# A change to a kernel

A Trainium2 kernel in raw Bass. Each change is traced through the code before it is run; then its result is given, and at the end why.

## The inputs

From the reference program:

~~~python
D_MODEL = 1024
BATCH = 1
SEQ = 256
DEPTH = 1
MIX_WIDTH = 256
CONV_K = 3
GMLP_GROUPS = 4
GMLP_CHUNK = 128
HEAD_DIM = 64
SB_HEADS = MIX_WIDTH // HEAD_DIM
FOX_HEADS = MIX_WIDTH // HEAD_DIM
Q_BLOCK = 128
N_BRANCH = 4
FFN_HIDDEN = -(-8 * D_MODEL // (3 * 256)) * 256
EPS = 1e-6
IN_SPLIT_SIZES = (MIX_WIDTH, MIX_WIDTH, MIX_WIDTH, 2 * MIX_WIDTH, MIX_WIDTH, MIX_WIDTH, MIX_WIDTH,
                  MIX_WIDTH, MIX_WIDTH, MIX_WIDTH, FOX_HEADS, N_BRANCH * D_MODEL)
N_IN = sum(IN_SPLIT_SIZES)
GRID_W = 64
CTX_LEN = 256
N_HEADS = 8
HEAD_DIM_2 = D_MODEL // 16
QK_W = N_HEADS * 2 * HEAD_DIM_2
V_W = N_HEADS * 2 * HEAD_DIM_2
ATTN_SCALE = HEAD_DIM_2 ** -0.5
ROT_FREQS = HEAD_DIM_2 // 4
ROPE_BASE = 10000.0
LAMBDA_STD = 0.1
F_GROUPS = 4
F_GROUP_DIM = D_MODEL // 8
F_W = F_GROUPS * F_GROUP_DIM
Q_OFF = 0
K_OFF = Q_OFF + QK_W
V_OFF = K_OFF + QK_W
F_OFF = V_OFF + V_W
GA_OFF = F_OFF + F_W
GF_OFF = GA_OFF + D_MODEL
PROJ_W = GF_OFF + D_MODEL
N_GROUPS = 4
def setup_inputs(seed=0):
    out = dict(first_inputs(seed))
    for name, value in second_inputs(seed + 1).items():
        if name != "x":
            out[name + "_2"] = value
    return out
def setup_inputs(seed=0):
    import zlib
    import numpy as np
    out = dict(_drawn_inputs(seed))
    spreads = {}
    factors = {'gmlp_ln_g': 5.027,
     'gmlp_ln_b': 8.0,
     'fox_q_norm_g': 7.164,
     'fox_k_norm_g': 6.886,
     'b_mod_2': 3.91,
     'norm1_g_2': 8.0,
     'norm2_g_2': 7.775,
     'lam_q1_2': 64.0,
     'lam_k1_2': 64.0,
     'lam_q2_2': 6.037,
     'lam_k2_2': 5.57,
     'subln_g_2': 8.0,
     'b_router_group_2': 8.0,
     'b_router_expert_2': 8.0,
     'final_g_2': 8.15}
    for name, (base, spread) in spreads.items():
        noise = np.random.default_rng([zlib.crc32(name.encode()), seed]).standard_normal(out[name].shape)
        drawn = base * np.exp(spread * noise) if base else spread * noise
        out[name] = __import__('jax').numpy.asarray(drawn.astype(out[name].dtype))
    for name, factor in factors.items():
        out[name] = (out[name] * factor).astype(out[name].dtype)
    return out
~~~

## The kernel

This version passes the check below. Parts that the changes do not touch are left out, as marked.

~~~python
from contextlib import ExitStack
import numpy as np
import concourse.bass as bass
from concourse import mybir
F32 = mybir.dt.float32
F32R = mybir.dt.float32r
ALU = mybir.AluOpType
ACT = mybir.ActivationFunctionType
AX = mybir.AxisListType
P = 128
D = 1024
SEQ = 256
# ... lines 13 to 30 left out
COL = 512
# ... lines 32 to 64 left out
    parts["cos"] = np.cos(angle.astype(np.float64))
    parts["sin"] = np.sin(angle.astype(np.float64))
    w = 2 * np.pi * np.outer(tok, tok) / SEQ
    dft = np.concatenate([np.cos(w), np.sin(w)], 1) / np.sqrt(SEQ)
    parts["dft_tok"] = dft.reshape(TT, P, 2 * SEQ).transpose(1, 0, 2).reshape(P, -1)
    w = 2 * np.pi * np.outer(i, i) / P
    parts["dft_cos"] = np.cos(w) / np.sqrt(P)
    parts["dft_nsin"] = -np.sin(w) / np.sqrt(P)
    parts["mod_pick"] = (i[:, None] % 32 == np.arange(2)[None, :]) * 1.0
    parts["rev"] = np.tile(np.array([4.0, 3.0, 2.0, 1.0]), (P, 1))
    parts["rev16"] = np.tile(np.arange(16.0, 0.0, -1.0), (P, 1))
    parts["first_slot"] = np.tile(np.arange(NEXP) * WIN, (P, 1))
    parts["group_slot"] = np.tile(np.arange(GROUPS) * GROUP_SLOTS, (P, 1))
    parts["slots"] = np.tile(np.arange(GROUP_SLOTS), (P, 1))
    at, start = {}, 0
    for name, a in parts.items():
        at[name] = (start, a.shape[1])
        start += a.shape[1]
    return np.concatenate(list(parts.values()), 1).astype(np.float32), at
TABLES, TABLE_AT = shape_tables()
RESIDENT = TABLE_AT["slots"][0]
ROWS = {}
for _name, _n in (("norm_mix_g", 8), ("norm_ffn_g", 8), ("norm1_g_2", 8), ("norm2_g_2", 8), ("c_2", 8),
                  ("c_ctx_2", 8), ("b_mod_2", 48), ("w_conv", 6), ("subln_g_2", 1)):
    ROWS[_name] = (sum(n for _, n in ROWS.values()), _n)
N_ROWS = sum(n for _, n in ROWS.values())
def plan_chunks(a):
    def cols(w, start, n=COL):
        return w[:, start:start + n].rearrange("(k p) n -> p k n", p=P)
    w_in, w_ffn, w_in2, w_mod = a["w_in"][0], a["w_ffn_in"][0], a["w_in_2"][0], a["w_mod_2"][0]
    out = [("in", cols(w_in, s, min(COL, GATE_RAW - s))) for s in W_IN_STARTS]
    out += [("gate", cols(w_in, GATE_RAW + COL * i)) for i in range(8)]
    wb = a["w_branch"][0].rearrange("n c d -> (n c) d")
    out += [("branch", cols(wb, COL * h)) for h in range(2)]
    mod = [("mod_T", cols(w_mod, D * part + COL * h)) for part in (0, 1, 3, 4) for h in range(2)]
    out1 = [("out1", cols(a["w_out"][0], COL * h)) for h in range(2)]
    out += [mod[0], mod[1], out1[0], mod[2], mod[3], out1[1]]
    out += [("kc", cols(w_in2, K_OFF + COL * i)) for i in range(2)]
    wo = a["w_ffn_out"][0]
    def ffn(kind, i):
        n = min(COL, FFN - COL * i)
        if kind == "ffn_o":
            return kind, wo[COL * i:COL * i + n, :].rearrange("(k p) n -> p k n", p=P)
        return kind, cols(w_ffn, COL * i + (FFN if kind == "ffn_u" else 0), n)
    out.append(ffn("ffn_g", 0))
    for i in range(FFN_GROUPS):
        out.append(ffn("ffn_u", i))
        if i + 1 < FFN_GROUPS:
            out.append(ffn("ffn_g", i + 1))
        out.append(ffn("ffn_o", i))
        if i < 4:
            out.append(mod[i + 4])
    out += [("vc", cols(w_in2, V_OFF + COL * i)) for i in range(2)]
    for name, start, n in (("q", Q_OFF, 2), ("k", K_OFF, 2), ("v", V_OFF, 2), ("f", F_OFF, 1), ("g2", GA_OFF, 4)):
        out += [(name, cols(w_in2, start + COL * i)) for i in range(n)]
    out.append(("fo", a["w_four_out_2"][0].rearrange("(k p) n -> p k n", p=P)))
    out.append(("mod_g1", cols(w_mod, 2 * D)))
    out += [("ao", cols(a["w_attn_out_2"][0], COL * h)) for h in range(2)]
    out.append(("mod_g1", cols(w_mod, 2 * D + COL)))
    out += [("out2", cols(a["w_out_2"][0], COL * h)) for h in range(2)]
    out += [("mod_g2", cols(w_mod, 5 * D + COL * h)) for h in range(2)]
    return out
def plan_late(a):
    gate, up, down = (a[f"w_exp_{n}_2"][0] for n in ("gate", "up", "down"))
    whole = {}
    for e in range(NEXP):
        whole["gate", e] = gate[e].rearrange("(h p k) n -> p h k n", p=P, k=4)
        whole["up", e] = up[e].rearrange("(h p k) n -> p h k n", p=P, k=4)
        whole["down", e] = down[e].rearrange("(h p k) n -> p h k n", p=P, k=2)
    order = []
    for e in range(NEXP + 1):
        if e < NEXP:
            order += [("gate", e, 0), ("up", e, 0), ("gate", e, 1), ("up", e, 1)]
        if e >= 1:
            order += [("down", e - 1, 0), ("down", e - 1, 1)]
    return whole, order
def plan_units(chunks):
    pieces, units, of_chunk = [], [], []
    for c, (name, src) in enumerate(chunks):
        _, ks, n = src.shape
# ... lines 145 to 151 stand in the diff
            pieces.append(dict(chunk=c, k0=k0, ks=kn, n=n, units=[]))
            for k in range(k0, k0 + kn, per_unit):
                pieces[-1]["units"].append(len(units))
                of_chunk[c].append(len(units))
                units.append(dict(piece=len(pieces) - 1, chunk=c, k0=k, ks=min(per_unit, k0 + kn - k), n=n, maker=maker))
    counts = dict(split=0, dve=0, pool=0, used=0)
    for u, unit in enumerate(units):
        if unit["maker"]:
            unit["split"] = counts["split"]
            unit["lo"] = counts[unit["maker"]]
            counts["split"] += 1
            counts[unit["maker"]] += 1
            if u != of_chunk[unit["chunk"]][-1] and chunks[unit["chunk"]][0] != "branch":
                unit["used"] = counts["used"]
                counts["used"] += 1
    return pieces, units, of_chunk
def block_pair_kernel(nc, a, out):
    chunks = plan_chunks(a)
    pieces, units, units_of = plan_units(chunks)
    index = {}
    for i, (name, _) in enumerate(chunks):
        index.setdefault(name, []).append(i)
    split_units = [u for u, unit in enumerate(units) if unit["maker"]]
    expert_weights, late_order = plan_late(a)
    late_at = {job: f for f, job in enumerate(late_order)}
    ctx = ExitStack()
    with ctx:
        def sb(name, shape, dt=F32):
            return ctx.enter_context(nc.sbuf_tensor(name, shape, dt))
        sems = {}
        def sem(name):
            if name not in sems:
                sems[name] = ctx.enter_context(nc.semaphore(name))
            return sems[name]
        ring = sb("ring", [P, RING * SLOT])
        tables_base = nc.sbuf_base
        tables = sb("tables_sb", [P, RESIDENT])
        x = sb("x_sb", [P, TT, D])
        late_base = nc.sbuf_base
        w_hi = sb("w_hi", [P, UNITS * UNIT], F32R)
        w_lo = sb("w_lo", [P, UNITS * UNIT], F32R)
        acts = sb("acts", [P, 10240], F32R)
        late = nc.alloc_sbuf_tensor_at("late_ring", [P, 9 * SLOT], F32, offset=late_base)
        assert nc.sbuf_base >= late_base + 4 * 9 * SLOT
        arena_base = nc.sbuf_base
        arena = sb("arena", [P, 19456])
        arena_r = nc.alloc_sbuf_tensor_at("arena_rounded", [P, 6144], F32R, offset=arena_base)
        ys_r = nc.alloc_sbuf_tensor_at("ys_rounded", [P, SLOT], F32R, offset=arena_base + 4 * 14336)
        spent = TABLE_AT["strict_neg"][0]
        assert spent + TT * D <= TABLE_AT["mod_pick"][0]
        x_low = nc.alloc_sbuf_tensor_at("x_low", [P, TT, D], F32R, offset=tables_base + 4 * spent)
        feat_cols = sb("feat_cols", [P, N_ROWS])
        late_feats = sb("late_feats", [P, 3, KT])
        lnw = sb("lnw", [P, 2, MIX])
        qk_g = sb("qk_g", [P, 2, HD])
        junk_head = sb("junk_head", [P, P])
        bs = sb("bs", [P, 2, P])
        bf = sb("bf", [P, HEADS1])
        rb = sb("rb", [P, 20])
        modT = sb("modT", [P, 4, KT, 2])
        silu_c = sb("silu_c", [P, KT, 2])
        crowded = sb("crowded", [1, 1], mybir.dt.int32)
        half_root = sb("half_root", [P, 16])
        st = sb("st", [P, 416])
        PG = ctx.enter_context(nc.psum_tensor("gemm_ps", [P, 4, 512], F32))
        PM = ctx.enter_context(nc.psum_tensor("mix_ps", [P, 4, 512], F32))
        def at(start, *dims):
            n = int(np.prod(dims))
            v = arena[:, start:start + n]
            if len(dims) == 1:
                return v
            names = "abcd"[:len(dims)]
            return v.rearrange(f"p ({' '.join(names)}) -> p {' '.join(names)}", **dict(zip(names, dims)))
        def tab(name, *dims):
            s, n = TABLE_AT[name]
            v = tables[:, s:s + n]
            if not dims:
                return v
            names = "abcd"[:len(dims)]
            return v.rearrange(f"p ({' '.join(names)}) -> p {' '.join(names)}", **dict(zip(names, dims)))
# ... lines 232 to 326 left out
        def part(w, u):
            unit = units[u]
            b = unit["split"] % UNITS * UNIT
# ... lines 330 to 360 left out
        def after(u, n=3):
            v = split_units[min(units[u]["split"] + n, len(split_units) - 1)]
            late = units_of[index["mod_g2"][0]][0]
            return min(v, late) if u < late else v
        def make_hi(act, u):
            unit = units[u]
            landed_wait(act, unit["piece"])
            if unit["split"] >= UNITS:
                act.wait_ge(*unit_done(split_units[unit["split"] - UNITS]))
            nc.scalar.activation(part(w_hi, u), raw_unit(u), ACT.Copy).then_inc(hi_made, 1)
        def make_lo(eng, u):
            unit = units[u]
            eng.wait_ge(hi_made, unit["split"] + 1)
            eng.tensor_tensor(part(w_lo, u), raw_unit(u), part(w_hi, u), ALU.subtract).then_inc(lo_made[unit["maker"]], 1)
        step = {}
        n_steps = 0
        for name, n in (("in", 6), ("gate", 8), ("branch", 8), ("mod_a", 2), ("out1a", 1), ("mod_b", 2),
                        ("out1b", 1), ("kc", 2), ("ffn", 16), ("ctx2", 2), ("vc", 2), ("q", 2), ("k", 2), ("v", 2), ("f", 1), ("g2", 4),
# ... lines 379 to 417 left out
        def last_product(i):
# ... lines 419 to 421 left out
            c = index[name].index(i)
# ... lines 423 to 425 left out
            if name == "ffn_o":
                return sem("ffn_made"), c + 1
            steps = {"branch": step["branch"] + 4 * c + 3, "out1": out1_step(c),
                     "fo": step["y"] + 1, "ao": step["y"] + 3 + c}
            of = {"ffn_g": gate_step, "ffn_u": up_step}
            return of_step(of[name](c) if name in of else steps[name] if name in steps else step[name] + c)
        def unit_done(u):
# ... lines 433 to 435 left out
            if chunks[unit["chunk"]][0] == "branch":
                p = step["branch"] + 4 * index["branch"].index(unit["chunk"]) + unit["k0"] // 2
# ... lines 438 to 445 left out
        def _(sp):
# ... lines 447 to 461 left out
            def load_first(c):
                if c == index["ao"][0]:
# ... lines 464 to 466 left out
                elif c == index["ao"][1]:
                    sp.wait_ge(*last_product(index["fo"][0]))
# ... lines 469 to 472 left out
                elif c == index["out2"][0]:
                    sp.wait_ge(*last_product(index["ao"][1]))
                    for slot in after_ao:
                        load_late(FIRST + slot)
                elif c == index["out2"][1]:
# ... lines 478 to 480 left out
                elif c == index["mod_g2"][1]:
                    for o in index["out2"]:
                        sp.wait_ge(*last_product(o))
            for i, q in enumerate(pieces):
                if i >= RING:
                    for u in pieces[i - RING]["units"]:
                        if units[u]["maker"]:
                            sp.wait_ge(lo_made[units[u]["maker"]], units[u]["lo"] + 1)
                        else:
                            sp.wait_ge(*last_product(units[u]["chunk"]))
                src = chunks[q["chunk"]][1][:, q["k0"]:q["k0"] + q["ks"], :]
                sp.dma_start(raw(i), src).then_inc(landed[i % RING], 16)
                if units_of[q["chunk"]][-1] in q["units"]:
                    load_first(q["chunk"])
            for slot in after_out2:
                load_late(FIRST + slot)
            for slot in after_all:
                last_here = [q for i, q in enumerate(pieces) if i % RING == slot - after_all[0]][-1]
                sp.wait_ge(*last_product(last_here["chunk"]))
                load_late(FIRST + slot)
            for f in range(FIRST + LATE_RING, len(late_order)):
                sp.wait_ge(late_used, f - LATE_RING + 1)
                load_late(f)
            sp.wait_ge(sem("crowded_ready"), 1)
            again = sp.value_load(crowded[0:1, 0:1], min_val=0, max_val=1)
            with sp.If(again == 1):
                sp.wait_ge(late_used, len(late_order))
                for i in range(TT * NEXP):
                    e = i % NEXP
                    if i >= 1:
                        sp.wait_ge(sem("rest_down"), i)
                    for h in range(2):
                        sp.dma_start(whole_chunk(0)[:, 4 * h:4 * h + 4, :], expert_weights["gate", e][:, h, :, :]).then_inc(sem("rest_in"), 16)
                        sp.dma_start(whole_chunk(1)[:, 4 * h:4 * h + 4, :], expert_weights["up", e][:, h, :, :]).then_inc(sem("rest_in"), 16)
                    sp.wait_ge(sem("rest_up"), i + 1)
                    for h in range(2):
                        sp.dma_start(whole_down()[:, 2 * h:2 * h + 2, :], expert_weights["down", e][:, h, :, :]).then_inc(sem("rest_in"), 16)
            for t in range(TT):
                sp.wait_ge(sem("out_ready"), t + 1)
                sp.dma_start(out[0, t * P:(t + 1) * P, :], XN3[:, t, :]).then_inc(sem("out_sent"), 16)
            sp.wait_ge(sem("out_sent"), 16 * TT)
        @block.gpsimd
        def _(pool):
            def load(dst, src, name, n=16):
                pool.dma_start(dst, src).then_inc(sem(name), n)
            roots = [0]
            def root(v):
                roots[0] += 1
                pool.wait_ge(sem("var_ready"), roots[0])
                nc.gpsimd.tensor_tensor(v, v, half_root[:, 0:v.shape[1]], ALU.pow).then_inc(sem("root_ready"), 1)
            def norm_roots(name):
                for t in range(TT):
                    j = 2 * NORM[name] + t
                    root(rs[:, j:j + 1])
            pool.memset(half_root[:, :], -0.5).then_inc(sem("exponent"), 1)
            pool.memset(XC[:, :, 0:2], 0.0).then_inc(sem("pad_ready"), 1)
            pool.wait_ge(sem("exponent"), 1)
            norm_roots("x1")
            load(lnw[:, 0, :], a["gmlp_ln_g"].partition_broadcast(P), "small")
            load(lnw[:, 1, :], a["gmlp_ln_b"].partition_broadcast(P), "small")
            load(qk_g[:, 0, :], a["fox_q_norm_g"].partition_broadcast(P), "small")
            load(qk_g[:, 1, :], a["fox_k_norm_g"].partition_broadcast(P), "small")
            for g in range(4):
                h = 64 * (g % 2)
                load(bs[h:h + 64, g // 2, :], a["b_spatial"][0, g:g + 1, :].partition_broadcast(64), "small")
            load(bf[:, :], a["fox_forget_b"].partition_broadcast(P), "small")
            def by_partition(v):
                return v.rearrange("(h p k) -> p h k", p=P, k=4)
            for j in range(2):
                load(late_feats[:, j, :].rearrange("p (h k) -> p h k", h=2), by_partition(a["b_mod_2"][0, (3 + j) * D:(4 + j) * D]), "small")
            load(late_feats[:, 2, :].rearrange("p (h k) -> p h k", h=2), by_partition(a["norm2_g_2"][0]), "small")
            for j, n in enumerate(("lam_q1_2", "lam_k1_2", "lam_q2_2", "lam_k2_2")):
                load(lamv[:, j, :], a[n].partition_broadcast(P), "small2")
            load(rb[:, 0:4], a["b_router_group_2"].partition_broadcast(P), "small2")
            load(rb[:, 4:20], a["b_router_expert_2"].partition_broadcast(P), "small2")
            at_unit = [0]
            def lo_up_to(u):
                while at_unit[0] <= u:
                    if units[at_unit[0]]["maker"] == "pool":
                        make_lo(pool, at_unit[0])
                    at_unit[0] += 1
            def end_of(name, c=-1):
                return units_of[index[name][c]][-1]
            lo_up_to(end_of("in", 2) + 3)
            root(gm[:, 2:4])
            lo_up_to(end_of("in", 5))
            root(fs[:, 40:56])
            lo_up_to(end_of("gate", 6))
            pool.wait_ge(sem("branch_T"), 2)
# ... lines 570 to 578 stand in the diff
            root(ds[:, 32:48])
            pool.wait_ge(sem("heads_rows"), HEADS2 * TT)
            load(BROWS[0:2, :], a["b_mod_2"][0, 2 * D:3 * D].rearrange("(h n) -> h n", n=COL), "gate_bias")
            load(BROWS[2:4, :], a["b_mod_2"][0, 5 * D:6 * D].rearrange("(h n) -> h n", n=COL), "gate_bias")
            load(FINAL, a["final_g_2"].rearrange("(o n) -> o n", o=1).partition_broadcast(P), "late_in")
            for h in range(2):
                load(wr[:, 4 * h:4 * h + 4, 0:4], a["w_router_group_2"][0, h * COL:(h + 1) * COL].rearrange("(p k) n -> p k n", k=4), "late_in")
            for h in range(2):
                load(wr[:, 4 * h:4 * h + 4, 4:20], a["w_router_expert_2"][0, h * COL:(h + 1) * COL].rearrange("(p k) n -> p k n", k=4), "late_in")
            load(IOTA, a["tables"][:, RESIDENT:RESIDENT + GROUP_SLOTS], "late_in")
            lo_up_to(end_of("out2"))
            root(x4_r)
            lo_up_to(len(units) - 1)
            norm_roots("last")
        @block.tensor
        def _(pe):
            mm = nc.tensor.matmul
            def turn(name, src, groups=range(4)):
                j = TURN[name]
                pe.wait_ge(rows_ready, TT * (j + 1))
                for b in groups:
                    for k in (2 * b, 2 * b + 1):
                        for t in range(TT):
                            last = nc.tensor.transpose(turned_to(name, k)[:, t * P:(t + 1) * P], src[:, t, k * P:(k + 1) * P], ident)
                    last.then_inc(turned, 1)
            second_half = []
            def cols_ready(name):
                pe.wait_ge(cols_dve, 2 * TURN[name] + 1)
                second_half.append(2 * TURN[name] + 2)
            def product(c, outs, first=True, final=True, after_unit=()):
                for n, u in enumerate(units_of[c]):
                    product_unit(u, outs, first, final)
                    if n < len(after_unit):
                        after_unit[n]()
            def product_unit(u, outs, first, final):
                unit = units[u]
                if second_half and unit["k0"] + unit["ks"] > 4 and chunks[unit["chunk"]][0] != "fo":
                    pe.wait_ge(cols_dve, max(second_half))
                    second_half.clear()
                pe.wait_ge(hi_made, unit["split"] + 1)
                pe.wait_ge(lo_made[unit["maker"]], unit["lo"] + 1)
                hi, lo = part(w_hi, u), part(w_lo, u)
                at_end = u == units_of[unit["chunk"]][-1]
                for dst, kind, x_of, sel, opens, (s, n) in outs:
                    for j in range(unit["ks"]):
                        k = unit["k0"] + j
                        a_, b_ = first and k == 0 and opens, final and at_end and j == unit["ks"] - 1
                        xh, xl, wh, wl = x_of(0, k), x_of(1, k), hi[:, j, sel], lo[:, j, sel]
                        if kind == "rows":
                            mm(dst, xh, wh, start=a_, stop=False, skip_group_check=True)
                            mm(dst, xh, wl, start=False, stop=False, skip_group_check=True)
                            last = mm(dst, xl, wh, start=False, stop=b_, skip_group_check=True)
                        else:
                            mm(dst, wh, xh, start=a_, stop=False, skip_group_check=True)
                            mm(dst, wh, xl, start=False, stop=False, skip_group_check=True)
                            last = mm(dst, wl, xh, start=False, stop=b_, skip_group_check=True)
                    if at_end and n:
                        last.then_inc(s, n)
                if not at_end:
                    last.then_inc(sem("unit_used"), 1)
            def tokens(r, t, k0=0, src=None):
                v = place[:, r] if src is None else src
                return lambda h, k: v[:, h, k0 + k, t * P:(t + 1) * P]
            def rows(p, x_of, n=COL):
                return [(bank(p, t)[:, 0:n], "rows", x_of(t), slice(0, n), True, (made[p % 2], 1)) for t in range(TT)]
            def four_cols(p, r, tiles=4):
                return [(bank(p, m // 2)[:, m % 2 * SEQ:(m % 2 + 1) * SEQ], "cols", lambda h, k: place[:, r, h, k, :],
                         slice(m * P, (m + 1) * P), m % 2 == 0,
                         (made[p % 2], m % 2 * (2 if tiles == 2 else 1))) for m in range(tiles)]
            pe.wait_ge(sem("tables_in"), 16)
            pe.wait_ge(sem("vec_rows"), 16 * len(ROWS))
            nc.tensor.transpose(PM[:, 0, 0:N_ROWS], VROWS[0:N_ROWS, :], ident[0:N_ROWS, 0:N_ROWS]).then_inc(sem("consts_turned"), 1)
            pe.wait_ge(sem("ws_in"), 16)
            for g in range(4):
                last = nc.tensor.transpose(PM[:, 1, g * P:(g + 1) * P], WS[:, g, :], ident)
            last.then_inc(sem("consts_turned"), 1)
            pe.wait_ge(sem("consts_read"), 2)
            turn("x1", XN)
            cols_ready("x1")
            i = index["in"][0]
# ... lines 659 to 750 left out
            for c in range(8):
                pair_free_wait(pe, step["gate"] + c)
                product(index["gate"][c], rows(step["gate"] + c, lambda t: tokens(0, t)))
                if c in between:
                    between[c]()
            for half in range(2):
                c = index["branch"][half]
                for u in units_of[c]:
# ... lines 759 to 763 left out
                    pe.wait_ge(hi_made, unit["split"] + 1)
                    pe.wait_ge(lo_made[unit["maker"]], unit["lo"] + 1)
# ... lines 766 to 773 left out
            def whole(c):
                held = sorted({units[u]["piece"] for u in units_of[c]})
# ... lines 776 to 783 left out
            def modulation_rows(c):
                p = mod_step(c)
                pair_free_wait(pe, p)
                strips(p, SILU_B, whole(index["mod_T"][c]), range(KT)).then_inc(made[p % 2], 1)
# ... lines 788 to 794 left out
            def out1(half):
                pair_free_wait(pe, out1_step(half))
                product(index["out1"][half], rows(out1_step(half), lambda t: tokens(0, t)))
# ... lines 798 to 804 left out
            out1(0)
# ... lines 806 to 810 left out
            out1(1)
            cols_ready("ctx")
            for c in range(2):
                pair_free_wait(pe, step["kc"] + c)
                product(index["kc"][c], four_cols(step["kc"] + c, 1), after_unit=[lambda: None, lambda: turn("x2", XN)] if c == 1 else ())
# ... lines 816 to 821 left out
            up(index["ffn_g"][0], gate_step(0), 0)
            for c in range(FFN_GROUPS):
                up(index["ffn_u"][c], up_step(c), 0, after_unit=[lambda: modulation_cols(c + 3)] if 1 <= c <= 4 else ())
                if c + 1 < FFN_GROUPS:
                    up(index["ffn_g"][c + 1], gate_step(c + 1), 0)
# ... lines 827 to 835 left out
                product(index["ffn_o"][c], outs, first=(c == 0), final=(c == FFN_GROUPS - 1))
# ... lines 837 to 839 left out
            for c in range(2):
                pair_free_wait(pe, step["vc"] + c)
                product(index["vc"][c], rows(step["vc"] + c, lambda t: tokens(0, t)), after_unit=[lambda: None, lambda: turn("x3", X3_ROWS)] if c == 1 else ())
            cols_ready("x3")
            for c in range(2):
                pair_free_wait(pe, step["q"] + c)
                product(index["q"][c], four_cols(step["q"] + c, 1))
# ... lines 847 to 855 left out
            for c in range(2):
                pair_free_wait(pe, step["k"] + c)
                product(index["k"][c], four_cols(step["k"] + c, 1), after_unit=pieces_between(2 + 2 * c))
            for c in range(2):
                pair_free_wait(pe, step["v"] + c)
                product(index["v"][c], rows(step["v"] + c, lambda t: tokens(1, t)), after_unit=pieces_between(6) if c == 0 else ())
            pair_free_wait(pe, step["f"])
            product(index["f"][0], rows(step["f"], lambda t: tokens(1, t)))
# ... lines 864 to 903 left out
            def fo_unit(i):
                product_unit(units_of[index["fo"][0]][i], fo_outs, True, True)
# ... lines 906 to 908 left out
            for n in range(N + 2):
                if n < N:
# ... lines 911 to 914 left out
                    product_unit(units_of[index["g2"][c]][q], rows(p, lambda t: tokens(1, t)), True, True)
# ... lines 916 to 927 left out
            def mod_rows(name, c, k0=0, k1=KT):
# ... lines 929 to 931 left out
                last = strips(p, SILU_E, whole(index[name][c]), range(k0, k1))
# ... lines 933 to 946 left out
            for half in range(2):
                pair_free_wait(pe, step["y"] + 3 + half)
                product(index["ao"][half], rows(step["y"] + 3 + half, lambda t: tokens(0, t)),
# ... lines 950 to 978 left out
            for half in range(2):
                pair_free_wait(pe, step["out2"] + half)
                product(index["out2"][half], rows(step["out2"] + half, lambda t: tokens(1, t)),
# ... lines 982 to 1141 left out
        def _(act):
# ... lines 1143 to 1149 left out
            def hi_up_to(u):
                while at_unit[0] <= min(u, len(units) - 1):
                    if units[at_unit[0]]["maker"]:
                        make_hi(act, at_unit[0])
                    at_unit[0] += 1
            def hi_for(name, c=-1):
                hi_up_to(after(units_of[index[name][c]][-1]))
# ... lines 1157 to 1271 left out
            hi_for("out1", 0)
# ... lines 1273 to 1276 left out
            hi_for("out1", 1)
            act.wait_ge(sem("x_1"), 4)
            norm_squares("x2", x, JUNK)
            hi_for("kc", 0)
            def take_kc(c):
                p = step["kc"] + c
# ... lines 1283 to 1286 left out
            hi_up_to(units_of[index["kc"][1]][-1])
            cols("x2", 0, TF, scale=lambda k: feat("norm_ffn_g", k))
            hi_for("kc", 1)
            take_kc(1)
            for c in range(6):
                p = gate_step(c)
                if c >= 2:
                    hi_for("ffn_o", c - 2)
                    mod_copy(c + 2)
                hi_for("ffn_g", c)
# ... lines 1297 to 1303 left out
            hi_for("ffn_o", 4)
            hi_for("ffn_o")
# ... lines 1306 to 1314 left out
            hi_for("vc", 0)
            take_v("vc", 0, 0)
            hi_up_to(units_of[index["vc"][1]][-1])
            cols("x3", 1, TF, scale=lambda k: modT[:, 1, k, 0:1], shift=lambda k: modT[:, 0, k, 0:1])
            hi_for("vc", 1)
            take_v("vc", 1, 0)
# ... lines 1321 to 1356 left out
            for n in range(N):
                hi_up_to(after(units_of[index["g2"][n // 4]][n % 4]))
# ... lines 1359 to 1371 left out
            hi_up_to(units_of[index["fo"][0]][-1])
# ... lines 1373 to 1441 left out
        def _(dve):
# ... lines 1443 to 1465 left out
            def lo_up_to(u):
                while at_unit[0] <= min(u, len(units) - 1):
                    if units[at_unit[0]]["maker"] == "dve":
                        make_lo(dve, at_unit[0])
                    at_unit[0] += 1
            def lo_for(name, c=-1):
                lo_up_to(after(units_of[index[name][c]][-1]))
            def split(dst_hi, dst_lo, src, last_sem):
# ... lines 1474 to 1518 left out
            lo_up_to(1)
            dve.wait_ge(sem("consts_read"), 2)
            cols("x1", 0, TF, scale=lambda k: feat("norm_mix_g", k))
            lo_up_to(units_of[1][-1])
# ... lines 1523 to 1534 left out
            split(place[:, 1, 0, 0:2, :], place[:, 1, 1, 0:2, :], CC, "branch_T")
# ... lines 1536 to 1579 left out
            link(V_.tensor_tensor(T1, T1, tab("strict_neg").unsqueeze(1).to_broadcast([P, 4, 384]), ALU.add))
            dve.wait_ge(sem("fox_ln"), 1)
            link(V_.tensor_tensor(fs[:, 0:8], fs[:, 0:8], fs[:, 8:16], ALU.subtract))
            V_.tensor_copy(NLF.rearrange("p t h n -> p (t h) n"), fs[:, 0:8].unsqueeze(2).to_broadcast([P, 8, P])).then_inc(sem("fox_f"), 1)
            dve.wait_ge(sem("stick_c"), 1)
            V_.tensor_tensor(T1, T1, PM[:, :, 0:384], ALU.subtract).then_inc(sem("stick_logw"), 1)
            dve.wait_ge(sem("spatial_mix"), 1)
            dve.wait_ge(freed[(p + 1) % 2], 2)
            m4 = PM[:, 1, :].rearrange("p (j t n) -> p j t n", j=2, t=TT)
            mixed = XC[:, :, 0:SEQ]
            y4 = mixed.rearrange("p j (t n) -> p j t n", t=TT)
            for j in range(2):
                ins = V_.tensor_tensor(y4[:, j], m4[:, j], bs[:, j, :].unsqueeze(1).to_broadcast([P, TT, P]), ALU.add)
                if j == 0:
                    link(ins)
                else:
                    ins.then_inc(sem("spatial_read"), 1)
            dve.wait_ge(sem("spatial_read"), 1)
            link(V_.tensor_tensor(U, mixed, U, ALU.mult))
            split(place[:, 1, 0, 2:4, :], place[:, 1, 1, 2:4, :], U, "branch_T")
            dve.wait_ge(sem("stick_o"), 1)
            o = PM[:, 0, :].rearrange("p (j q) -> p j q", j=2)
            split(place[:, 1, 0, 4:6, :], place[:, 1, 1, 4:6, :], o, "branch_T")
            dve.wait_ge(sem("branch_T"), 3)
            V_.nop().then_inc(sem("stick_o_read"), 1)
            dve.wait_ge(sem("fox_s"), 1)
            mx = fs[:, 16:24]
            link(V_.tensor_reduce(mx[:, 0:4], PM[:, :, 0:P], AX.X, ALU.max))
            link(V_.tensor_reduce(mx[:, 4:8], PM[:, :, P:384], AX.X, ALU.max))
            nF = fs[:, 60:68]
            link(V_.tensor_copy(nF, PM[:, 0, 384:392]))
            link(V_.tensor_tensor(mx, mx, nF, ALU.subtract))
            link(V_.tensor_tensor(fs[:, 24:32], mx, nF, ALU.add))
            V_.tensor_scalar(fs[:, 24:32], fs[:, 24:32], -1.0, None, ALU.mult).then_inc(sem("fox_max"), 1)
            dve.wait_ge(sem("fox_e"), 8)
            link(V_.reciprocal(fs[:, 32:40], fs[:, 32:40]))
            link(V_.tensor_tensor(T2[:, :, 0:P], T2[:, :, 0:P], fs[:, 32:36].unsqueeze(2).to_broadcast([P, 4, P]), ALU.mult))
            V_.tensor_tensor(T2[:, :, P:384], T2[:, :, P:384], fs[:, 36:40].unsqueeze(2).to_broadcast([P, 4, 2 * P]), ALU.mult).then_inc(sem("fox_p"), 1)
            dve.wait_ge(sem("fox_p_turned"), 1)
            V_.tensor_copy(T3, PM[:, :, 0:384]).then_inc(sem("fox_pT"), 1)
            dve.wait_ge(sem("fox_o"), 1)
            split(place[:, 1, 0, 6:8, :], place[:, 1, 1, 6:8, :], o, "branch_T")
            link(V_.memset(SILU_B, 0.0))
            dve.wait_ge(sem("silu_c"), 1)
            V_.tensor_copy(SILU_B[:, :, 0:2], silu_c[:, :, :]).then_inc(sem("silu_B"), 1)
            for half in range(2):
                for n in range(4):
                    p = step["branch"] + 4 * half + n
                    for t in range(TT):
                        pair_wait(dve, p, t)
                        if (half, n, t) == (0, 0, 0):
                            dve.wait_ge(freed[(step["gate"] + 7) % 2], 2 * ((step["gate"] + 7) // 2 + 1))
                            dve.wait_ge(freed[(step["gate"] + 6) % 2], 2 * ((step["gate"] + 6) // 2 + 1))
                        g = sg(2 * n + half, t)
                        m = XN[:, t, half * COL:(half + 1) * COL]
                        if n == 0:
                            V_.tensor_tensor(m, g, bank(p, t), ALU.mult).then_inc(freed[p % 2], 1)
                        else:
                            tmp = TMP[:, t, :]
                            V_.tensor_tensor(tmp, g, bank(p, t), ALU.mult).then_inc(freed[p % 2], 1)
                            dve.wait_ge(freed[p % 2], 2 * (p // 2) + t + 1)
                            ins = V_.tensor_tensor(m, m, tmp, ALU.add)
                            if half == 1 and n == 3:
                                ins.then_inc(rows_ready, 1)
                            else:
                                link(ins)
            cols("merged", 0, TF)
            modulation(0)
            modulation(1)
            norm_rows("ctx", CTX, CTX, True)
            def add_out1(half):
                p = out1_step(half)
                for t in range(TT):
                    pair_wait(dve, p, t)
                    xs = x[:, t, half * COL:(half + 1) * COL]
                    V_.tensor_tensor(xs, xs, bank(p, t), ALU.add).then_inc(sem("x_1"), 1)
                    dve.wait_ge(sem("x_1"), 2 * half + t + 1)
                    V_.nop().then_inc(freed[p % 2], 1)
            add_out1(0)
            modulation(2)
# ... lines 1660 to 1667 stand in the diff
            def hidden(p, buf, dst, tiles, done):
                for b in range(tiles // 2):
                    pair_wait(dve, p, b)
                    V_.tensor_tensor(buf[:, 2 * b:2 * b + 2, :], buf[:, 2 * b:2 * b + 2, :],
                                     bank(p, b).rearrange("p (j q) -> p j q", j=2), ALU.mult).then_inc(freed[p % 2], 1 if tiles == 4 else 2)
                dve.wait_ge(freed[p % 2], 2 * (p // 2 + 1))
                split(dst[:, 0, 0:tiles, :], dst[:, 1, 0:tiles, :], buf[:, 0:tiles, :], done)
            for c in range(FFN_GROUPS):
                lo_for("ffn_u", c)
                dve.wait_ge(sem("silu_done"), 2 * c + (2 if c < FFN_GROUPS - 1 else 1))
                if c >= 2:
                    dve.wait_ge(sem("ffn_made"), c - 1)
                if 1 <= c <= 4:
                    modulation(c + 3)
                hidden(up_step(c), SILU[:, c % 2], hidden_at(1)[:, c % 2],
                       4 if c < FFN_GROUPS - 1 else 2, "ffn_hidden")
            lo_for("ffn_o")
            cols("ctx2", 0, TF_C, scale=lambda k: modT[:, 1, k, 1:2], shift=lambda k: modT[:, 0, k, 1:2])
            dve.wait_ge(sem("small2"), 16 * 6)
            for j in range(2):
                link(V_.tensor_tensor(lamv[:, 2 * j, :], lamv[:, 2 * j, :], lamv[:, 2 * j + 1, :], ALU.mult))
                V_.tensor_reduce(ds[:, j:j + 1], lamv[:, 2 * j, :], AX.X, ALU.add).then_inc(sem("lam_sums"), 1)
            dve.wait_ge(sem("lam_exp"), 1)
            link(V_.tensor_tensor(ds[:, 4:5], ds[:, 2:3], ds[:, 3:4], ALU.subtract))
# ... lines 1692 to 1697 stand in the diff
                    xs = x[:, t, half * COL:(half + 1) * COL]
# ... lines 1699 to 1704 stand in the diff
                raw, rot = RAW[:, j % 2, :, :], ROT[:, j % 2, :, :]
                dve.wait_ge(sem("rope_raw"), j + 1)
                dve.wait_ge(sem("rope_rot"), j + 1)
                link(V_.tensor_tensor(rot, PM[:, j % 2, :].rearrange("p (a q) -> p a q", a=2),
                                      tab("sin").unsqueeze(1).to_broadcast([P, 2, SEQ]), ALU.mult))
                link(V_.tensor_tensor(dst, raw, tab("cos").unsqueeze(1).to_broadcast([P, 2, SEQ]), ALU.mult))
                V_.tensor_tensor(dst, dst, rot, ALU.add).then_inc(sem("rope_done"), 1)
                dve.wait_ge(sem("rope_done"), j + 1)
            V_.nop().then_inc(sem("kv_ready"), 4)
            for g in range(4):
                dve.wait_ge(sem("four_2"), g + 1)
                split(four[:, 0, g, :], four[:, 1, g, :], PM[:, 2 + g % 2, 0:SEQ], "four_B")
            N = HEADS2 * TT
            for n in range(N):
                nm = ds[:, 16 + 2 * (n % 2):18 + 2 * (n % 2)]
                sums = ds[:, 20 + 2 * (n % 2):22 + 2 * (n % 2)]
                dve.wait_ge(sem("scores"), n + 1)
                link(V_.tensor_reduce(ds[:, 8:10], PM[:, 0:2, :], AX.X, ALU.max))
                V_.tensor_scalar(nm, ds[:, 8:10], -HD ** -0.5, None, ALU.mult).then_inc(sem("nmax"), 1)
                if n >= 1:
                    dve.wait_ge(sem("diff_turned"), n)
                    if n >= 3:
                        dve.wait_ge(sem("heads_made"), n - 2)
                    V_.tensor_copy(AA[:, (n - 1) % 2, :], PM[:, 2, :]).then_inc(sem("diff_T"), 1)
                dve.wait_ge(sem("probs"), 2 * n + 2)
                link(V_.reciprocal(ds[:, 12:14], sums))
                link(V_.tensor_scalar(PP[:, n % 2, 1, :], PP[:, n % 2, 1, :], ds[:, 13:14], lam, ALU.mult, ALU.mult))
                V_.scalar_tensor_tensor(PP[:, n % 2, 0, :], PP[:, n % 2, 0, :], ds[:, 12:13], PP[:, n % 2, 1, :],
                                        ALU.mult, ALU.subtract).then_inc(sem("diff"), 1)
            dve.wait_ge(sem("diff_turned"), N)
            V_.tensor_copy(AA[:, (N - 1) % 2, :], PM[:, 2, :]).then_inc(sem("diff_T"), 1)
            link(V_.memset(SILU_E, 0.0))
            link(V_.tensor_copy(SPREAD, tab("mod_pick")[:, 0:1].to_broadcast([P, P])))
            V_.tensor_copy(SILU_E[:, :, 0:1], silu_c[:, :, 0:1]).then_inc(sem("silu_E"), 1)
            dve.wait_ge(sem("heads_squares"), N)
            r = ds[:, 32:48]
            inv_sqrt(V_.tensor_scalar(r, r, 1.0 / P, EPS, ALU.mult, ALU.add))
            dve.wait_ge(sem("heads_rows"), N)
            for t in range(TT):
                ht = O[:, t, :].rearrange("p (h d) -> p h d", d=P)
                rt = r[:, t * HEADS2:(t + 1) * HEADS2]
                V_.tensor_tensor(ht, ht, rt.unsqueeze(2).to_broadcast([P, HEADS2, P]), ALU.mult).then_inc(rows_ready, 1)
            for half in range(2):
                p = step["y"] + half
                for t in range(TT):
                    pair_wait(dve, p, t)
                    g = SG2[:, 1, t, half * COL:(half + 1) * COL]
                    V_.scalar_tensor_tensor(Y[:, t, half * COL:(half + 1) * COL], g, 1.0, bank(p, t), ALU.add, ALU.mult).then_inc(freed[p % 2], 1)
            def take_gate(p, c, dst):
                pair_wait(dve, p, 1)
                V_.tensor_copy(dst[:, c * COL:(c + 1) * COL], bank(p, 1)).then_inc(freed[p % 2], 2)
                dve.wait_ge(freed[p % 2], 2 * (p // 2) + 2)
            cols("heads", 0, HEADS_T, scale=lambda k: feat("subln_g_2"))
            take_gate(step["y"] + 2, 0, G1)
            for half in range(2):
                p = step["y"] + 3 + half
                for t in range(TT):
                    pair_wait(dve, p, t)
                    g = SG2[:, 0, t, half * COL:(half + 1) * COL]
                    tmp = XN3[:, t, 0:COL]
                    ys = Y[:, t, half * COL:(half + 1) * COL]
                    V_.scalar_tensor_tensor(tmp, g, 1.0, bank(p, t), ALU.add, ALU.mult).then_inc(freed[p % 2], 1)
                    dve.wait_ge(freed[p % 2], 2 * (p // 2) + t + 1)
                    ins = V_.tensor_tensor(ys, ys, tmp, ALU.add)
                    if half == 1:
                        ins.then_inc(rows_ready, 1)
                    else:
                        link(ins)
            cols("y2", 1, Y_T, scale=lambda k: 0.5)
            dve.wait_ge(sem("router_bias"), 1)
            V_.tensor_tensor(wr_scaled, wr, modT[:, 3, :, 0:1].to_broadcast([P, KT, 20]), ALU.mult)
            V_.tensor_tensor(rb[:, :], rb[:, :], PM[:, 0, 0:20], ALU.add).then_inc(sem("router_scaled"), 1)
            take_gate(step["y"] + 5, 1, G1)
            for half in range(2):
                p = step["out2"] + half
                for t in range(TT):
                    pair_wait(dve, p, t)
                    xs = x[:, t, half * COL:(half + 1) * COL]
                    tmp = XN3[:, t, half * COL:(half + 1) * COL]
                    V_.tensor_tensor(tmp, G1[:, half * COL:(half + 1) * COL], bank(p, t), ALU.mult).then_inc(freed[p % 2], 1)
# ... lines 1785 to 1985 left out
~~~

## The check

Each version is built for the chip and then run in the instruction-level simulator with its race detector on. The run must end, and the outputs must be finite and agree with the reference within bounds. A version can fail by a data race, a semaphore race, a deadlock, NaN or inf, wrong values, a read of memory that it has not written, or a refusal by the build. The simulator fills memory that was never written with NaN and refuses most reads of bytes that still belong to an earlier tile.

## Change 1, to the kernel above

~~~diff
--- before.py
+++ after.py
@@ -145,7 +145,7 @@
         split = not name.startswith("mod")
         per_piece = 4 if n <= COL else 2
         per_unit = per_piece // 2 if split else per_piece
-        maker = None if not split else "dve" if c < 2 or name in ("ffn_g", "ffn_u", "ffn_o") else "pool"
+        maker = None if not split else "dve" if c < 2 or name in ("kc", "vc", "ffn_g", "ffn_u", "ffn_o") else "pool"
         of_chunk.append([])
         for k0 in range(0, ks, per_piece):
             kn = min(per_piece, ks - k0)
@@ -570,9 +570,8 @@
             load(CTX, a["ctx_2"][0].rearrange("(t p) d -> p t d", p=P), "ctx_in")
             lo_up_to(end_of("out1", 0))
             norm_roots("ctx")
-            lo_up_to(end_of("kc", 0))
+            lo_up_to(end_of("out1"))
             norm_roots("x2")
-            lo_up_to(end_of("vc", 0))
             norm_roots("x3")
             lo_up_to(end_of("g2"))
             lo_up_to(end_of("fo"))
@@ -1660,8 +1659,10 @@
             modulation(3)
             dve.wait_ge(sem("mod_cols"), 1)
             cols("ctx", 1, TF_C, scale=lambda k: modT[:, 1, k, 1:2], shift=lambda k: modT[:, 0, k, 1:2])
+            lo_up_to(units_of[index["kc"][0]][2])
             add_out1(1)
             norm_rows("x2", x, XN, True)
+            lo_up_to(units_of[index["kc"][1]][-1])
             dve.wait_ge(rows_ready, TT * (TURN["x2"] + 1))
             V_.nop().then_inc(rows_ready, TT)
             cols("x2", 0, TF, scale=lambda k: feat("norm_ffn_g", k))
@@ -1692,6 +1693,7 @@
             lam = ds[:, 5:6]
             link(V_.tensor_scalar(lam, ds[:, 4:5], 0.2, None, ALU.add))
             link(V_.tensor_scalar(feat("subln_g_2"), feat("subln_g_2"), 0.8, None, ALU.mult))
+            lo_up_to(units_of[index["vc"][0]][2])
             dve.wait_ge(sem("ffn_made"), FFN_GROUPS)
             for t in range(TT):
                 for half in range(2):
@@ -1699,6 +1701,7 @@
                     V_.tensor_tensor(xs, xs, PM[:, 2 * t + half, :], ALU.add).then_inc(sem("x_2"), 1)
             dve.wait_ge(sem("x_2"), 4)
             norm_rows("x3", x, X3_ROWS, True)
+            lo_up_to(units_of[index["vc"][1]][-1])
             cols("x3", 1, TF, scale=lambda k: modT[:, 1, k, 0:1], shift=lambda k: modT[:, 0, k, 0:1])
             for j in range(8):
                 dst = QT[:, 2 * j:2 * j + 2, :] if j < 4 else KTT[:, 2 * (j - 4):2 * (j - 4) + 2, SEQ:2 * SEQ]
~~~

### Trace

1. Hunks in order.
- `maker`: the `kc` and `vc` chunks move from `pool` to `dve`. This changes `unit["lo"]` and both `lo_made` counts; `split` and `used` are unchanged.
- Pool: `lo_up_to(end_of("kc", 0))` becomes `end_of("out1")`, and the `vc` call goes.
- DVE: `lo_up_to` to kc0[2] before `add_out1(1)`, and to kc1[-1] after `norm_rows("x2")`.
- DVE: to vc0[2] before the `ffn_made` wait.
- DVE: to vc1[-1] after `norm_rows("x3")`.

2. Sizes. A kc or vc chunk has ks=8, n=512: `per_piece` 4, `per_unit` 2, so 2 pieces and 4 units; index [2] is the third. The count behind `UNITS` is left out, but a split unit is at most 1024 words, SLOT is 2048 if a piece fills it, and `9 * SLOT` must fit in w_hi+w_lo+acts: 2·1024·UNITS+10240 ≥ 18432, so UNITS ≥ 4. The tightest value, 4, is used below.

3. Counts. `unit["lo"]` follows chunk order, and each engine's `at_unit` walks that order. PE and SP both wait on `lo_made[units[u]["maker"]]` with the new number. DVE gains 16 increments and Pool loses 16, with one incrementing engine per semaphore.

4. Does Pool still make out1[1]? `end_of("out1")` has c=-1, the last unit of out1[1]. It precedes `norm_roots("x2")`, whose variances follow `add_out1(1)`. No root is dropped or reordered. Pool's later walk skips kc, vc and ffn and makes q onward.

5. Can DVE hang at kc0[2]? ACT's `hi_for("out1", 1)` goes three split units past out1[1][3], exactly to kc0[2], before `act.wait_ge(sem("x_1"), 4)`. That hi reuses the slot of out1[1][2]. PE must finish out1[1][2], which needs Pool's lo and a free pair. Could a left-out PE or ACT line before it need `add_out1(1)`? That function itself waits for the out1[1] product, so such a dependence would have hung the passing version. ACT's out1[1][3] hi is in the same contiguous walk. The wait closes.

6. kc1[-1]. `norm_rows("x2")` has already passed ACT's squares and Pool's roots. ACT then makes kc0[3] to kc1[2], and `hi_up_to(units_of[index["kc"][1]][-1])` makes kc1[3] before ACT's `cols("x2")`. kc1[3] reuses kc0[3]; DVE supplies that lo earlier in the same walk, and ctx columns are ready. A possible `take_kc(0)` in left-out lines needs only that same product. PE's kc1 first half uses columns already produced, and `turn("x2")` rows already produced. The new walk requires no DVE `cols("x2")` first.

7. The old `lo_for` calls need rechecking, because vc is now DVE's. FFN is 2816, so there are six groups. ffn_o5 has ks=2, n=1024: one piece, two units. The sequence is u5[0..3], o5[0], o5[1], vc0[0]. Thus `lo_for("ffn_u", 5)` now also makes vc0[0] before `hidden(5)`. Does its hi need `hidden(5)`? Slot reuse is vc0[0]−4 = u5[2]. PE runs u5[2] before o5, and its lo was made earlier in this same walk. ACT reaches vc0[0] immediately after o5[1], either in a left-out walk or in `hi_for("ffn_o")`. Hence no cycle. With a four-slot ring, vc0's first piece replaces o4's last, whose lo is already made.

8. `lo_for("ffn_o")` now reaches vc0[2], making the later explicit call empty. vc0[2]−4 = o5[0], which PE can consume after `hidden(5)`; that stands earlier on DVE. ACT's `hi_for("ffn_o")` reaches exactly vc0[2]. Its second piece replaces u5's first in the four-slot case. This closes too.

9. vc1[-1]. vc0[3] reuses o5[1], covered by `ffn_made`. ACT makes through vc1[2], takes vc0, then makes vc1[3] before `cols("x3")`. vc1[3] reuses vc0[3], whose lo this DVE walk supplies. ctx2 columns were completed before the final sums; `turn("x3")` needs rows from `norm_rows("x3")`, already issued. Nothing waits for the following DVE columns.

10. Races. `make_hi` waits for `landed` and for the old unit's use; `make_lo` waits on `hi_made`, ordering its raw read and w_lo overwrite. PE waits on hi and lo. SP recycles a split unit's raw data only after lo. These waits handle cross-engine order without relying on issue order. The subtraction's SBUF inputs are legal on VectorE, whose arithmetic is FP32 by the Trainium skill's VectorE page; all operands start at partition 0. No neighbouring DVE instruction reads the new w_lo result.

11. The riskiest access is vc0[0]'s unannounced early lo in the last ffn trip. It closes through u5[2], not o5. No failure follows from the printed lines, so the forecast is a pass, with residual risk in left-out helpers.

Verdict before the run: it passes the check (chance of passing: 87 in 100).

### Result

The version passed the check. It also gave the right result on a Trainium2 chip.

## Why change 1 passed

A near version deadlocked:

~~~text
DeadlockException: Deadlock detected!
simulate(): machine quiescent with 46 timeline(s) still parked — deadlock:
  core 0 I-10018: parked on SemWait { wait: SyncWait { sync_type: semaphore, id: 104, ant_name: Some("hi_made"), wait_mode: sem_ge_imm, wait_value: Some(73), wait_reg: None }, receive_overhead_ns: 7 }
  core 0 I-1063: parked on SemWait { wait: SyncWait { sync_type: semaphore, id: 139, ant_name: Some("var_ready"), wait_mode: sem_ge_imm, wait_value: Some(7), wait_reg: None }, receive_overhead_ns: 35 }
[cut]
~~~

From that version to this one:

~~~diff
--- before.py
+++ after.py
@@ -571,4 +571,5 @@
             lo_up_to(end_of("out1", 0))
             norm_roots("ctx")
+            lo_up_to(end_of("out1"))
             norm_roots("x2")
             norm_roots("x3")
~~~

The easiest break is on Pool. Removing `lo_up_to(end_of("kc", 0))` also removes Pool's walk over the second `out1` chunk, which stays on Pool. The added `lo_up_to(end_of("out1"))` keeps that walk before `norm_roots("x2")`.

The near version differs only in lacking that line. By printed counts the split units are 24 `in`, 32 `gate`, 8 `branch` and 8 `out1`, so `hi_made` 73 belongs to the first `kc` unit. The parked wait is likely DVE's, in `lo_up_to(units_of[index["kc"][0]][2])`. With four unit slots, ACT's hi for it must wait for the first unit of the second `out1` chunk. PE cannot finish that unit without Pool's lo.

`var_ready` 7 matches Pool's first "x2" root, after two "x1", `gm`, `fs` and two "ctx" roots. DVE reaches that variance only after its first kc walk and `add_out1(1)`. The cycle is closed. The rule comes from the code: a lo needed before a root's variance must precede that root's wait on Pool. The message supports it, though it names no engines and its list is cut.

The trace in hindsight. The forecast was right, and steps 4 and 5 decided it: Pool makes the second `out1` chunk before the "x2" roots, and DVE's kc wait depends on that lo. Recounted: 16 increments move, the FFN has six groups, kc0[2] is split index 74 and reuses 70.

Step 11 ranked vc0[0] riskiest; the near run points at the `out1` walk. Steps 2 and 5 to 9 assumed four unit slots, and steps 7 and 8 also a four-slot ring; 73 fits four unit slots, but the ring size stays unprinted. Steps 5 to 9 also leaned on left-out PE or ACT lines, and step 10 on the left-out return line of `part`. The passing run settles the hang and race doubts for the simulator; the chip run gave the right result.

To carry over. When split work moves from one engine to another and a walk call is removed, list every unit that the old call also produced, and check that each unit left on the old engine is still made before that engine's next wait that depends on it.
